# A change to a kernel

A Trainium2 kernel in Tile. Each change is traced through the code before it is run; then its result is given, and at the end why.

## The inputs

From the reference program:

~~~python
D_MODEL = 1024
BATCH = 1
SEQ = 512
DEPTH = 2
N_BRANCH = 4
MIX_W = D_MODEL // N_BRANCH
HEAD_DIM = 64
CONV_A_K = 31
NA_HEADS = MIX_W // HEAD_DIM
NA_ROWS = 8
NA_COLS = 16
GRID_W = 64
DIL_HEADS = MIX_W // HEAD_DIM
DIL_PAIRS = ((128, 1), (512, 4), (2048, 16))
SWA_Q_HEADS = MIX_W // HEAD_DIM
SWA_KV_HEADS = SWA_Q_HEADS // 2
SWA_WINDOW = 128
Q_BLOCK = 128
ROPE_THETA = 500000.0
ROPE_DIMS = HEAD_DIM // 4
D_FF = 2816
FFN_CONV_K = 3
EPS = 1e-6
NEG_INF = -1e30
IN_SIZES = (
    N_BRANCH * D_MODEL,
    2 * MIX_W,
    3 * NA_HEADS * HEAD_DIM,
    3 * DIL_HEADS * HEAD_DIM,
    SWA_Q_HEADS * HEAD_DIM,
    2 * SWA_KV_HEADS * HEAD_DIM,
)
N_IN = sum(IN_SIZES)
IN_SPLITS = [int(s) for s in np.cumsum(IN_SIZES)[:-1]]
kernel_name = 'hybrid_gated_parallel_encoder'
_drawn_inputs = setup_inputs
def setup_inputs(seed: int = 0) -> dict:
    key = jax.random.key(seed)
    ks = jax.random.split(key, 24)
    f32 = jnp.float32
    def nrm(k, shape, scale):
        return jax.random.normal(k, shape, f32) * scale
    def gain(k, shape):
        return 1.0 + 0.02 * jax.random.normal(k, shape, f32)
    return {
        'x': nrm(ks[0], (BATCH, SEQ, D_MODEL), 1.0),
        'g_mix': gain(ks[1], (DEPTH, D_MODEL)),
        'w_in': nrm(ks[2], (DEPTH, D_MODEL, N_IN), D_MODEL ** -0.5),
        'gate_b': nrm(ks[3], (DEPTH, N_BRANCH, D_MODEL), 0.01),
        'a_conv_w': nrm(ks[4], (DEPTH, CONV_A_K, MIX_W), CONV_A_K ** -0.5),
        'a_conv_b': nrm(ks[5], (DEPTH, MIX_W), 0.01),
        'a_ln_g': gain(ks[6], (DEPTH, MIX_W)),
        'a_ln_b': nrm(ks[7], (DEPTH, MIX_W), 0.01),
        'na_qn': gain(ks[8], (DEPTH, HEAD_DIM)),
        'na_kn': gain(ks[9], (DEPTH, HEAD_DIM)),
        'na_rpb': nrm(ks[10], (DEPTH, NA_HEADS, 2 * NA_ROWS - 1, 2 * NA_COLS - 1), 0.1),
        'dil_qn': gain(ks[11], (DEPTH, HEAD_DIM)),
        'dil_kn': gain(ks[12], (DEPTH, HEAD_DIM)),
        'swa_qn': gain(ks[13], (DEPTH, HEAD_DIM)),
        'swa_kn': gain(ks[14], (DEPTH, HEAD_DIM)),
        'swa_sink': nrm(ks[15], (DEPTH, SWA_Q_HEADS), 1.0),
        'w_branch': nrm(ks[16], (DEPTH, N_BRANCH, MIX_W, D_MODEL), MIX_W ** -0.5),
        'w_out': nrm(ks[17], (DEPTH, D_MODEL, D_MODEL), D_MODEL ** -0.5),
        'g_ffn': gain(ks[18], (DEPTH, D_MODEL)),
        'w_up': nrm(ks[19], (DEPTH, D_MODEL, 2 * D_FF), D_MODEL ** -0.5),
        'ffn_conv_w': nrm(ks[20], (DEPTH, FFN_CONV_K, 2 * D_FF), FFN_CONV_K ** -0.5),
        'ffn_conv_b': nrm(ks[21], (DEPTH, 2 * D_FF), 0.01),
        'w_down': nrm(ks[22], (DEPTH, D_FF, D_MODEL), D_FF ** -0.5),
    }
def setup_inputs(seed=0):
    import zlib
    import numpy as np
    out = dict(_drawn_inputs(seed))
    spreads = {}
    factors = {'g_mix': 4.214,
     'gate_b': 8.0,
     'a_conv_b': 5.786,
     'a_ln_g': 4.534,
     'a_ln_b': 8.0,
     'na_qn': 8.0,
     'na_kn': 8.0,
     'na_rpb': 5.194,
     'dil_qn': 8.0,
     'dil_kn': 8.0,
     'swa_qn': 8.0,
     'swa_kn': 8.0,
     'swa_sink': 8.0,
     'g_ffn': 2.801,
     'ffn_conv_b': 5.59}
    for name, (base, spread) in spreads.items():
        noise = np.random.default_rng([zlib.crc32(name.encode()), seed]).standard_normal(out[name].shape)
        drawn = base * np.exp(spread * noise) if base else spread * noise
        out[name] = __import__('jax').numpy.asarray(drawn.astype(out[name].dtype))
    for name, factor in factors.items():
        out[name] = (out[name] * factor).astype(out[name].dtype)
    return out
~~~

## The kernel

This version passes the check below. Parts that the changes do not touch are left out, as marked.

~~~python
from contextlib import ExitStack
from itertools import chain
import numpy as np
import concourse.bass as bass
from concourse import mybir
F32 = mybir.dt.float32
F32R = mybir.dt.float32r
I32 = mybir.dt.int32
AF = mybir.ActivationFunctionType
ALU = mybir.AluOpType
AX = mybir.AxisListType
PSUM = bass.MemoryType.PSUM
P = 128
L = 2
D = 1024
S = 512
KT = D // P
NB = S // P
DFF = 2816
# ... lines 20 to 26 stand in the diff
    for i, g in enumerate(SEVEN):
        for n, at in (('A11', 0), ('S3', 4), ('A22', 6), ('S2', 8), ('A12', 9), ('S1', 10), ('S4', 12)):
            slots[7 * i + at] = ('seven', g, n)
    steps = [w for g in range(SEVEN[0]) for w in whole(g)]
    after = [w for g in range(SEVEN[-1] + 1, NP2) for w in whole(g)]
    own = [slots[t] for t in sorted(slots)]
    late = [('held',) + w[1:] for w in after[:2]]
    own = own[:-4] + late[:1] + own[-4:-1] + late[1:] + own[-1:]
    return steps[:-2] + own[:1] + steps[-2:] + own[1:] + [('free',) + w[1:] for w in after[:2]] + after[2:]
UP_STEPS = up_steps()
GATE_STEPS = [('ga', 'A11'), ('ga', 'A12'), ('gb', 'A11'), ('gb', 'A12'), ('ga', 'S3'), ('ga', 'A22'), ('gb', 'S3'),
              ('gb', 'A22'), ('ga', 'S2'), ('ga', 'S1'), ('gb', 'S2'), ('gb', 'S1'), ('ga', 'S4'), ('gb', 'S4')]
MIX = (0, 1, 4, 5, 2, 3, 6, 7)
EARLY = (15, 16, 17, 18, 19, 20)
EPS = 1e-6
BIG = 1e30
EB = 4
LAG = 3
FIRST = 4000
_PAR = {}
_npar = 0
for _n, _w in (('g_mix', 8), ('g_ffn', 8), ('gate_b', 32), ('a_conv_w', 62), ('a_conv_b', 2), ('ln_g', 2),
# ... lines 49 to 52 left out
C_ID, C_ONE, C_COS, C_SIN, C_DIL, C_SWA = 0, 128, 136, 200, 264, 1160
NCST = 1544
NRES = C_DIL
WARM = 18
PHASE = 24
PHASES = [tuple(range(j, min(j + 2, NP2))) for j in range(0, NP2, 2)]
ORDER = (1, 2, 3, 0)
COL_A, COL_NA, COL_DIL, COL_SWA = 4096, 4608, 5376, 6144
def weight_units():
# ... lines 62 to 69 left out
    for n in ORDER[:3]:
        for d in range(8):
            units.append(('in_d', n * D + d * P, 1024))
# ... lines 73 to 78 left out
    for g in range(NP2):
        if g in SEVEN:
# ... lines 81 to 89 left out
def pack_weights(w_in, w_branch, w_out, w_up, w_down):
    out = np.empty((L, WLEN), np.float32)
    for l in range(L):
        off = 0
        for kind, a, n in UNITS:
# ... lines 95 to 103 left out
            elif kind == 'quarter':
                g, r, c = a
                if g in ('ga', 'gb'):
                    src = w_in[l][:, ORDER[3] * D:(ORDER[3] + 1) * D].reshape(4, 2, P, 2, 2, 2, P)
# ... lines 108 to 175 left out
class Trunk:
# ... lines 177 to 180 left out
    def weights(self, upto, ahead=3000, parts=1, queue=None):
        nc = self.nc
        while self.w_emitted < min(upto, len(self.w_list)):
# ... lines 184 to 189 left out
            with self.tc.high_priority(offset=ahead):
                self.w_fast = (self.w_fast + 1) % 4 if n == 0 else 0
                if n == 0 and self.w_fast in (3, 0):
                    raw = self.fp.tile([P, 1024], F32, name="w_raw", tag="w_more", bufs=2)
                else:
                    raw = self.wpool.tile([P, 1024], F32, name="w_raw", tag="w_raw", bufs=2)
                hi = self.wpool.tile([P, 1024], F32R, name="w_hi", tag="w_hi", bufs=3)
                lo = self.wpool.tile([P, 1024], F32R, name="w_lo", tag="w_lo", bufs=3)
                src = pieces()
                n = sum(p.shape[1] for p in src)
                if len(src) == 1:
                    cut = [slice(i * n // parts, (i + 1) * n // parts) for i in range(parts)]
# ... lines 202 to 206 left out
                for i in range(parts):
                    s = slice(i * n // parts, (i + 1) * n // parts)
                    w = nc.scalar.activation(hi[:, s], raw[:, s], AF.Copy)
                    self.first_hi = self.first_hi or w
                    nc.vector.tensor_tensor(lo[:, s], raw[:, s], hi[:, s].bitcast(F32), ALU.subtract)
            self.w_ready.append((hi, lo))
# ... lines 213 to 217 left out
    def mm(self):
        return self.psum.tile([P, 512], F32, name="mm", tag="mm", bufs=4)
    def aux(self):
        return self.psum.tile([P, 512], F32, name="aux", tag="aux", bufs=4)
    def prod(self, ps, wh, wl, xh, xl, start, stop):
        mm = self.nc.tensor.matmul
        mm(ps, lhsT=wh, rhs=xh, start=start, stop=False)
        mm(ps, lhsT=wh, rhs=xl, start=False, stop=False)
        self.last_mm = mm(ps, lhsT=wl, rhs=xh, start=False, stop=stop)
# ... lines 227 to 233 left out
        return self.tc.high_priority(offset=FIRST)
    def block(self, ps):
        hi, lo = self.unit()
        for k in range(KT):
            s = slice(k * P, (k + 1) * P)
            self.prod(ps, hi[:, s], lo[:, s], self.Xh[k], self.Xl[k], k == 0, k == KT - 1)
            if k == KT // 2 - 1:
                self.tick()
    def rsqrt(self, pool, x, shape, y):
        self.newton(x, pool.tile(shape, I32, name="rs_i", tag="rs_i", bufs=2),
                    pool.tile(shape, F32, name="rs_q", tag="rs_q", bufs=2), y)
    def newton(self, x, ii, q, y):
        v = self.nc.vector
        v.tensor_single_scalar(ii, x.bitcast(I32), 1, ALU.logical_shift_right)
        v.tensor_scalar(y.bitcast(I32), ii, -1.0, float(0x5f3759df), ALU.mult, ALU.add)
        for _ in range(3):
            v.scalar_tensor_tensor(q, y, -0.5, y, ALU.mult, ALU.mult)
            v.tensor_tensor(q, q, x, ALU.mult)
            v.scalar_tensor_tensor(y, q, 1.5, y, ALU.add, ALU.mult)
    def par(self, name, i, rows=slice(None)):
        c = _PAR[name] + i
        return self.prm[rows, c:c + 1]
    def start_norm(self, g):
        self.gains = lambda d: self.par(g, d)
        self.sqacc = self.norm.tile([P, S + PHASE], F32, name="sqacc", tag="RB", bufs=1)[:, :S]
        self.Xh, self.Xl = [], []
    def norm_tile(self, d, xn, pool, lead=False):
        nc = self.nc
        g = self.gains(d)
        xh = self.xpool.tile([P, S], F32R, name=f"xh{d}", tag=f"xh{d}", bufs=1)
        xl = self.xpool.tile([P, S], F32R, name=f"xl{d}", tag=f"xl{d}", bufs=1)
        if lead:
            nc.vector.tensor_scalar(xh[:, :256], xn[:, :256], g, None, ALU.mult)
            nc.scalar.activation(xh[:, 256:], xn[:, 256:], AF.Copy, scale=g)
        else:
            nc.scalar.activation(xh, xn, AF.Copy, scale=g)
        nc.vector.scalar_tensor_tensor(xl, xn, g, xh.bitcast(F32), ALU.mult, ALU.subtract)
        self.Xh.append(xh)
        self.Xl.append(xl)
        if d == 0:
            with self.tc.issue_after(self.first_hi.ins):
                nc.scalar.activation(self.sqacc, xn, AF.Square)
        else:
            sq = pool.tile([P, S], F32, name="sq", tag=self.sq_tag, bufs=2)
            nc.scalar.activation(sq, xn, AF.Square)
            nc.vector.tensor_tensor(self.sqacc, self.sqacc, sq, ALU.add)
    def broadcast_norm(self):
        nc = self.nc
# ... lines 282 to 302 stand in the diff
        nc = self.nc
        sqacc = self.sqacc
        self.rstd = self.norm.tile([P, NB], F32, name="rstd", tag="rstd", bufs=2)
        rstd = self.rstd
        def work():
            for _ in range(delay):
                yield
            ps = self.mm()
            for b in range(NB):
                nc.tensor.matmul(ps[:, b:b + 1], lhsT=sqacc[:, b * P:(b + 1) * P],
                                 rhs=self.cst[:, C_ONE:C_ONE + 1], start=True, stop=True)
            with self.first():
                v = self.norm.tile([P, NB], F32, name="ms", tag="ms", bufs=2)
                nc.vector.tensor_scalar(v, ps[:, 0:NB], 1.0 / D, EPS, ALU.mult, ALU.add)
                self.rsqrt(self.norm, v, [P, NB], rstd)
            row = self.dram.tile([S], F32, name="row", tag="row", bufs=2)
            nc.gpsimd.dma_start(row.rearrange("(p b) -> p b", p=P), rstd)
            for _ in range(mid):
                yield
            raw = self.scratch()
            nc.gpsimd.dma_start(raw, row.unsqueeze(0).broadcast_to([P, S]))
            for _ in range(later):
                yield
            self.RB = self.norm.tile([P, S + PHASE], F32, name="RB", tag="RB", bufs=1)[:, :S]
            nc.scalar.activation(self.RB.rearrange("q (b p) -> q b p", b=NB),
                                 raw.rearrange("q (p b) -> q b p", b=NB), AF.Copy)
            yield
        self.side.append(work())
    def glu(self):
        nc = self.nc
        for j in range(2):
# ... lines 334 to 336 left out
            ps = self.mm()
            self.block(ps)
            t = self.gp.tile([P, S], F32, name="t1", tag="t1", bufs=2)
            nc.vector.tensor_tensor(t, ps, self.RB, ALU.mult)
            th = self.gp.tile([P, S], F32, name="th", tag="th", bufs=3)
            nc.scalar.activation(th, t, AF.Tanh, scale=0.5)
            self.tick()
            ps = self.mm()
            self.block(ps)
            a = self.gp.tile([P, S], F32, name="t1", tag="t1", bufs=2)
            nc.vector.scalar_tensor_tensor(a, ps, 0.5, self.RB, ALU.mult, ALU.mult)
# ... lines 348 to 350 left out
    def conv(self):
# ... lines 352 to 354 left out
        for j in range(2):
            u = self.glu_u[j]
            acc = self.gp.tile([P, 542], F32, name="cv", tag="cv", bufs=4)[:, :S]
            w = lambda t: self.par('a_conv_w', j * 31 + t)
            v.tensor_scalar(acc, u[:, 0:S], w(0), self.par('a_conv_b', j), ALU.mult, ALU.add)
            for t in range(1, 31):
                self.after_mm(v.scalar_tensor_tensor(acc, u[:, t:t + S], w(t), acc, ALU.mult, ALU.add))
                if t % 5 != 2:
                    yield
            accs.append(acc)
        while not self.closing:
            yield
        mv = self.norm.tile([P, NB, 2], F32, name="mv", tag="mv", bufs=1)
        st = self.norm.tile([P, NB, 6], F32, name="bst", tag="bst", bufs=1)
        pss = []
        for h in range(2):
            ps = self.mm()
            for b in range(2):
                for j in range(2):
                    tb = 2 * h + b
                    nc.tensor.transpose(out=ps[:, (b * 2 + j) * P:(b * 2 + j + 1) * P],
                                        in_=accs[j][:, tb * P:(tb + 1) * P], identity=self.ident)
# ... lines 377 to 379 left out
            pss.append(ps)
        ve = self.norm.tile([P, NB], F32, name="ms", tag="ms", bufs=2)
        v.tensor_scalar(ve, mv[:, :, 1], 1.0, EPS, ALU.mult, ALU.add)
        r = self.norm.tile([P, NB], F32, name="rln", tag="rln", bufs=1)
        self.rsqrt(self.norm, ve, [P, NB], r)
        yield
# ... lines 386 to 413 left out
    def token_major(self, evac, banks=None):
        pss = [(banks or self.mm)() for _ in range(NB)]
        mm = self.nc.tensor.matmul
# ... lines 417 to 421 left out
        for k in range(KT - 2):
            if k % 2 == 0:
                hi, lo = self.unit()
# ... lines 425 to 427 left out
        hi, lo = self.unit()
# ... lines 429 to 437 left out
    def qk_stats(self, Q, nq, nk, rope):
# ... lines 439 to 441 left out
        ss = self.ap.tile([P, NB, 16], F32, name="ss", tag="ss", bufs=2)[:, :, :8]
# ... lines 443 to 468 left out
    def qk_norm(self, Q, nq, nk, gcol):
# ... lines 470 to 473 left out
        halves = (slice(0, 64), slice(64, 128))
# ... lines 475 to 487 left out
        steps = [[] for _ in range(4)]
# ... lines 489 to 539 left out
    def project_v(self, Vn, Vd):
        vn = self.ap.tile([P, 2, 2, 4, P], F32R, name="pt", tag="pt", bufs=2)
        turn = self.dram.tile([S // 8, 8, 4 * P], F32, name="turn", tag="turn", bufs=1)
# ... lines 543 to 580 left out
    def beside(self, g):
        done = []
        def work():
            yield from g
            done.append(True)
# ... lines 586 to 590 left out
    def attention(self, kind, V, yi):
# ... lines 592 to 654 left out
        def values(h, hf):
# ... lines 656 to 661 left out
            for n, (kb, qs) in enumerate(kbs):
# ... lines 663 to 674 left out
            with self.first():
                nc.scalar.activation(tmp, po[64:128, :256], AF.Copy)
                v.tensor_tensor(rows, two(po[0:64, :256]), two(tmp), ALU.add)
                v.tensor_tensor(rows, two(po[0:64, 256:]), rows, ALU.add)
            if h % 2 == 1 and hf == 1:
# ... lines 680 to 684 left out
                nc.scalar.activation(oh, s_, AF.Copy)
                v.tensor_tensor(ol, s_, oh.bitcast(F32), ALU.subtract)
        items = [(h, i) for h in range(4) for i in pairs[0] + pairs[1]]
        es, n = {}, len(items)
        for t in range(n + LAG + 2):
# ... lines 690 to 698 left out
            yield 'free' if t == n - 2 else None
    def gates(self, n, blocks=range(8)):
# ... lines 701 to 705 left out
        for d in blocks:
            ps = self.mm()
            self.block(ps)
            t1 = self.gp.tile([P, S], F32, name="t1", tag="t1", bufs=2)
            v.tensor_tensor(t1, ps, self.RB, ALU.mult)
            th = self.gp.tile([P, S], F32, name="th", tag="th", bufs=3)
            nc.scalar.activation(th, t1, AF.Tanh, scale=0.5, bias=self.gbh[:, n * 8 + d:n * 8 + d + 1])
# ... lines 713 to 721 left out
    def gate_forms(self):
# ... lines 723 to 725 left out
        def work():
            xs = []
            def load(j):
                x = self.op.tile([P, 1024], F32, name="xf", tag=f"mh{j}", bufs=1)
                for e in range(2):
                    self.paced(nc.gpsimd.dma_start(x[:, e * S:(e + 1) * S], self.xres[2 * j + e]))
                xs.append(x)
            load(0)
            yield
            for j in range(4):
                x = xs[j]
                if j < 3:
                    load(j + 1)
                for e in range(2):
                    s = slice(e * S, (e + 1) * S)
                    nc.scalar.activation(x[:, s], x[:, s], AF.Copy, scale=self.par('g_mix', 2 * j + e))
                yield
                b11, b12, b21, b22 = (x[:, n * 256:(n + 1) * 256] for n in range(4))
                t = self.op.tile([P, 1024], F32, name="forms", tag=f"ml{j % 2}", bufs=1)
                t1, t2, t3, t4 = (t[:, n * 256:(n + 1) * 256] for n in range(4))
                v.tensor_tensor(t3, b12, b22, ALU.subtract)
# ... lines 747 to 753 stand in the diff
                yield
        self.side.append(work())
    def gate_x(self, n, j):
        form = {'S1': 0, 'S2': 1, 'S3': 2, 'A22': 3}.get(n)
        if form is not None:
            return [t[:, form * 256:(form + 1) * 256] for t in self.gforms[j]]
        k, h = {'A11': (0, 0), 'A12': (1, 0), 'S4': (1, 1)}[n]
        return [t[2 * j + k][:, h * 256:(h + 1) * 256] for t in (self.Xh, self.Xl)]
    def gate_unit(self, g, n):
        b = g, {'S3': 'B', 'A22': 'B', 'A12': 'C'}.get(n, 'A')
        start = n in ('S3', 'A11', 'A12')
        if start:
            self.banks[b] = self.mm() if n == 'A12' else self.aux()
        ps = self.banks[b]
        hi, lo = self.unit()
        for e in range(2):
            o = ps[:, e * 256:(e + 1) * 256]
            for j in range(4):
                s = slice((2 * j + e) * P, (2 * j + e + 1) * P)
                xh, xl = self.gate_x(n, j)
                for i, (w, x) in enumerate(((hi, xh), (hi, xl), (lo, xh))):
# ... lines 775 to 778 left out
    def gate_done(self, g, n, ps):
        nc = self.nc
        v = nc.vector
        if n in ('A11', 'S3', 'S2'):
            tag, bufs = ("th", 3) if n == 'S2' else ("t1", 2) if n == 'A11' else ("xn", 2)
            t = self.svs[g, n] = (self.op if n == 'S3' else self.gp).tile([P, S], F32, name="sv", tag=tag, bufs=bufs)
            with self.first():
                nc.scalar.activation(t, ps, AF.Copy)
        if n == 'S2':
            r, h = 1, 0
            v.tensor_tensor(t, self.banks[g, 'B'], t, ALU.subtract)
# ... lines 790 to 792 left out
        elif n == 'S1':
            r, h, t = 1, 1, self.svs[g, 'S3']
            with self.first():
                v.tensor_tensor(t, t, ps, ALU.subtract)
# ... lines 797 to 801 left out
        cols = slice(h * 256, (h + 1) * 256)
        half = self.RB[:, cols].unsqueeze(1).broadcast_to([P, 2, 256])
        v.tensor_tensor(two(t), two(ps if n == 'S4' else t), half, ALU.mult)
        for e in range(2):
# ... lines 806 to 812 left out
            nc.scalar.activation(self.ths[d][:, cols], t[:, e * 256:(e + 1) * 256], AF.Tanh, scale=0.5,
                                 bias=self.gbh[:, c:c + 1])
    def last_gate(self):
        self.banks, self.svs, self.ths = {}, {}, [None] * 8
        self.MH = [None] * 8
        for i, (g, n) in enumerate(GATE_STEPS):
            self.gate_unit(g, n)
            if i in (11, 13):
                bu = self.unit()
                for q, d in enumerate(MIX[:4] if i == 11 else MIX[4:]):
                    self.branch(ORDER[3], d, bu, self.ths[d], q)
    def branch(self, n, d, bu, th, q=None):
        nc = self.nc
        v = nc.vector
        while self.Y[n] is None:
            self.tick()
        yh, yl = self.Y[n]
        q = d % 4 if q is None else q
        ps = self.mm()
        for k in range(2):
            s = slice((q * 2 + k) * P, (q * 2 + k + 1) * P)
# ... lines 834 to 840 left out
        t = self.gp.tile([P, S], F32, name="t1", tag="t1", bufs=2)
        v.scalar_tensor_tensor(t, th, 1.0, ps, ALU.add, ALU.mult)
        (v if n == ORDER[3] or n == ORDER[2] and d >= 4 else nc.gpsimd).tensor_tensor(m, m, t, ALU.add)
        if n == ORDER[3]:
# ... lines 845 to 847 left out
            nc.scalar.activation(mh, m, AF.Copy, scale=0.5)
            v.scalar_tensor_tensor(ml, m, 0.5, mh.bitcast(F32), ALU.mult, ALU.subtract)
            self.MH[d] = mh, ml
    def tick(self):
        for g in list(self.side):
            with self.tc.issue_after(self.last_mm.ins):
                r = next(g, 'end')
            if r == 'end':
                self.side.remove(g)
            if r in ('end', 'free') and g is self.head:
                self.head = None
                self.activate()
        self.served += self.pace
        while self.slow and self.served >= 0:
            us = next(self.slow[0], None)
            if us is None:
# ... lines 864 to 866 left out
        return bool(self.side)
    def activate(self):
        if self.head is None and self.waiting:
            self.head = self.waiting.pop(0)
            self.side.append(self.head)
# ... lines 872 to 874 left out
    def finish(self, g):
        while g in self.side or g in self.waiting:
            self.tick()
    def load_res(self, d, pool, tag="xr"):
        xr = pool.tile([P, S], F32, name="xr", tag=tag, bufs=2 if tag == "xr" else 1)
        self.nc.sync.dma_start(xr, self.xres[d])
        return xr
    def update(self, d, ps, pool, xr=None):
        nc = self.nc
        xr = xr or self.load_res(d, pool)
        xn = pool.tile([P, S], F32, name="xn", tag="xn", bufs=2)
# ... lines 886 to 923 stand in the diff
            return [t[:, form * 256:(form + 1) * 256] for t in self.forms[j]]
        k, h = {'A11': (0, 0), 'A12': (1, 0), 'S4': (1, 1)}[n]
        return [t[2 * j + k][:, h * 256:(h + 1) * 256] for t in (self.Xh, self.Xl)]
    def seven(self, g, n):
        nc = self.nc
        v = nc.vector
# ... lines 930 to 932 left out
        if start:
            st[bank] = self.mm() if bank == 'C' else self.aux()
        ps = st[bank]
        hi, lo = self.unit()
        for e in range(2):
            o = ps[:, e * 256:(e + 1) * 256]
            for j in range(4):
                s = slice((2 * j + e) * P, (2 * j + e + 1) * P)
                xh, xl = self.seven_x(n, j)
                for i, (w, x) in enumerate(((hi, xh), (hi, xl), (lo, xh))):
# ... lines 943 to 948 left out
        half = lambda h: self.RB[:, h * 256:(h + 1) * 256].unsqueeze(1).broadcast_to([P, 2, 256])
        place = lambda r, h: self.U[1 - r][:, :, 1 + h * 256:257 + h * 256]
        tags = {'A11': 0, 'S3': 2, 'S2': 4}
        if n in tags:
            st[n] = self.fp.tile([P, S], F32, name="sv", tag=f"e{tags[n] + g % 2}", bufs=1)
            with self.first():
                nc.scalar.activation(st[n], ps, AF.Copy)
        if n == 'S2':
            t = st['S2']
            v.tensor_tensor(t, st['B'], t, ALU.subtract)
# ... lines 959 to 962 left out
            v.tensor_tensor(place(0, 0), two(t), half(0), ALU.mult)
        elif n == 'S1':
            t = st['S3']
            with self.first():
                v.tensor_tensor(t, t, ps, ALU.subtract)
            v.tensor_tensor(place(1, 1), two(t), half(1), ALU.mult)
# ... lines 969 to 974 stand in the diff
    def conv_part(self, i, s):
        nc = self.nc
        v = nc.vector
        c = i + s * NF
        u = self.U[s][:, i % 2]
        y = self.fp.tile([P, S], F32, name=f"cy{s}", tag=f"cy{s}", bufs=2)
        w = lambda t: self.par('ffn_conv_w', c * 3 + t)
        nc.scalar.activation(y, u[:, 1:513], AF.Identity, scale=w(1), bias=self.par('ffn_conv_b', c))
        v.scalar_tensor_tensor(y, u[:, 0:512], w(0), y, ALU.mult, ALU.add)
        v.scalar_tensor_tensor(y, u[:, 2:514], w(2), y, ALU.mult, ALU.add)
        if s == 0:
            si = self.fp.tile([P, S], F32, name="fth", tag="fth", bufs=2)
# ... lines 987 to 991 left out
        if i % 2 == 0:
            self.fpair = self.fp.tile([P, 1024], F32, name="f", tag=f"fp{i // 2}", bufs=1)
# ... lines 994 to 998 left out
    def ffn(self, l, last):
        nc = self.nc
        v = nc.vector
        self.U = []
        for i in range(2):
            u = self.conv_tile(f"U{i}")
            nc.gpsimd.memset(u[:, :, 0:1], 0.0)
# ... lines 1006 to 1012 stand in the diff
            if kind == 'seven':
                self.seven(a, b)
                continue
            if kind == 'free':
                ps = held.pop((a, b))
            else:
                ps = self.mm()
                self.block(ps)
                self.tick()
            if kind == 'held':
                held[a, b] = ps
            else:
                v.tensor_tensor(self.U[b][:, a % 2, 1:513], ps, self.RB, ALU.mult)
# ... lines 1026 to 1031 left out
    def turn_res(self, d):
        nc = self.nc
        xr = self.fp.tile([P, S], F32, name="xr", tag="xr", bufs=2)
        nc.sync.dma_start(xr, self.xres[d])
        xn = self.fp.tile([P, S], F32, name="xn", tag="xn", bufs=2)
        nc.vector.transpose(xn, xr)
        rows = self.resT.rearrange("(i a) c -> a i c", a=32)
        for q in range(4):
            nc.sync.dma_start(rows[:, :, d * P + 32 * q:d * P + 32 * q + 32],
                              xn[32 * q:32 * q + 32].rearrange("a (i b) -> a i b", b=32))
# ... lines 1042 to 1055 left out
    def seven_unit(self, l, g, n):
        nc = self.nc
        q = lambda r, c: self.quarters[l][g, r - 1, c - 1]
        if n[0] == 'A':
            if n == 'A11':
                pool, tag = (self.op, "chain") if g in ('ga', 'gb') else (self.fp, "w_more")
                raw = pool.tile([P, 1024], F32, name="chain", tag=tag, bufs=2)
            else:
                raw = self.wpool.tile([P, 1024], F32, name="w_raw", tag="w_raw", bufs=2)
            nc.sync.dma_start(raw, q(int(n[1]), int(n[2])))
            self.raws[g, n] = raw
        else:
            raw = self.raws[g, 'A22' if n == 'S1' else 'A11']
        hi = self.wpool.tile([P, 1024], F32R, name="w_hi", tag="w_hi", bufs=3)
        lo = self.wpool.tile([P, 1024], F32R, name="w_lo", tag="w_lo", bufs=3)
        nc.scalar.activation(hi, raw, AF.Copy)
        nc.vector.tensor_tensor(lo, raw, hi.bitcast(F32), ALU.subtract)
# ... lines 1073 to 1075 left out
        return hi, lo
    def weight_sums(self, l):
        add = lambda *a, **k: self.paced(self.nc.gpsimd.dma_start(*a, **k))
# ... lines 1079 to 1087 left out
        b11, b12, b21, b22 = range(4)
        for d, s in ((s3, b12), (s1, b11)):
            for part, t, src in items:
                add(part(t, d), part(src, s))
                yield 9
        for d, s in ((s3, b11), (s1, b21)):
            for part, t, src in items:
                add(part(t, d), part(src, s), accum_op=ALU.add)
                yield 9
        for d, b, s in ((s2, s3, b21), (s4, s2, b22)):
            for part, t, src in items:
                add(part(t, d), part(t, b))
                yield 9
            for part, t, src in items:
                add(part(t, d), part(src, s), accum_op=ALU.add)
                yield 9
    def pair_tags(self, j):
        x = [f"x{n}{d}" for d in range(KT) for n in 'hl']
        late = [(f"lt{n // 2}", n % 2) for n in range(10)]
        hi = [f"fh{2 * j}", f"fh{2 * j + 1}"] if j < len(EARLY) else x[2 * (j - len(EARLY)):][:2]
        lo = ["lo", "lo"] if j == 0 else [(f"fp{j - 1}", 0), (f"fp{j - 1}", 1)]
        a = (["e0", "e1"], ["e2", "e3"], ["e4", "e5"], late[0:2], late[2:4], late[4:6],
             ["xr", "xr"], ["xn", "xn"], ["cy0", "cy0"], ["cy1", "cy1"], x[10:12])[j]
        s4 = (late[6:8], late[8:10], ["e6", "e7"], x[12:14], x[14:16], ["t3", "t2"])[j // 2]
        return hi + lo + a + s4
    def conv_tile(self, tag):
        shape = [P, 2, 514 + 56 * (tag == 'U1')] if tag[0] == 'U' else [P, S]
        return self.fp.tile(shape, F32, name=tag, tag=tag, bufs=1 if tag[0] == 'U' else 2)
    def split_pair(self, F, j, got):
        nc = self.nc
        v = nc.vector
        fi, fk = F[2 * j:2 * j + 2]
        def tile(t):
# ... lines 1121 to 1129 stand in the diff
        if j % 2 == 0:
            got['b'] = [tile(t) for t in tags[6:]]
        lo, hi = slice(0, 256), slice(256, 512)
        bh, bl = (t[:, (lo, hi)[j % 2]] for t in got['b'])
        a = self.fp.tile([P, S], F32, name="sum", tag="xr" if j < len(EARLY) else "fth", bufs=2)
        def split(h, l, x):
            nc.scalar.activation(h, x, AF.Copy)
            v.tensor_tensor(l, x, h.bitcast(F32), ALU.subtract)
        v.tensor_tensor(a[:, lo], fi[:, hi], fk[:, hi], ALU.subtract)
        v.tensor_tensor(fi[:, hi], fi[:, lo], fi[:, hi], ALU.subtract)
        v.tensor_tensor(a[:, hi], a[:, lo], fi[:, lo], ALU.subtract)
# ... lines 1141 to 1143 left out
        v.tensor_tensor(fk[:, lo], fk[:, lo], a[:, hi], ALU.add)
        split(bh, bl, fk[:, lo])
# ... lines 1146 to 1148 left out
    def down(self, F, last):
        nc = self.nc
        v = nc.vector
        mm = nc.tensor.matmul
        def prod(ps, x, w, c, start, stop, again=False):
            cols = slice(c * S, (c + 1) * S)
            mm(ps, lhsT=x[0], rhs=w[0][:, cols], start=start, stop=False, skip_group_check=again)
            mm(ps, lhsT=x[0], rhs=w[1][:, cols], start=False, stop=False, skip_group_check=again)
            self.last_mm = mm(ps, lhsT=x[1], rhs=w[0][:, cols], start=False, stop=stop, skip_group_check=again)
        got, todo = self.got, list(range(len(EARLY), NP2))
        A, B = ([self.mm() for _ in range(2)] for _ in range(2))
        E, C = ([self.aux() for _ in range(2)] for _ in range(2))
# ... lines 1161 to 1169 left out
        xt = {(b, 0): us[b // 2][:, b % 2, :S] for b in range(NB)}
        xt.update({(b, 1): self.conv_tile(f"cy{b % 2}") for b in range(NB)})
        if last:
            for b, h in ((2, 0), (3, 0), (0, 0), (1, 0), (2, 1), (3, 1), (0, 1), (1, 1)):
                nc.sync.dma_start(xt[b, h], self.resT[b * P:(b + 1) * P, h * S:(h + 1) * S])
            u = [self.fp.tile([P, S], F32, name="xn", tag="xn", bufs=2) for _ in range(2)]
        else:
            u = [xt[2, 1], xt[3, 1]]
            xr = [self.load_res(d, self.fp, f"e{d}" if d < 6 else "xr") for d in range(KT)]
        def add(t, x):
            v.tensor_tensor(t, t, x, ALU.add)
        for b in range(2):
            nc.scalar.activation(u[b], A[b], AF.Copy)
        for b in range(2):
            add(u[b], B[b])
        def less(t, x):
            v.tensor_tensor(t, t, x, ALU.subtract)
        for b in range(2):
# ... lines 1188 to 1191 left out
            else:
                v.tensor_tensor(t, u[b], C[b], ALU.add)
                v.tensor_tensor(t, E[b], t, ALU.subtract)
# ... lines 1195 to 1200 left out
        for banks, x, n, h in ((A, 'a12', 0, 1), (E, 'a22', 0, 0), (C, 's4', 2, 1)):
            whole = len(PHASES) - 2 * (banks is C)
            for js in PHASES[:whole]:
                w = self.unit()
                for e, j in enumerate(js):
                    for b in range(2):
                        prod(banks[b], got[j][x][b], w, e, False, j == NP2 - 1, True)
                if banks is C and not last and js[0] < 4:
                    for d in js:
                        self.update(d, self.turn_back(xt, d), self.fp, xr[d])
            ws = [(js, self.unit()) for js in PHASES[whole:]]
            for b in range(2):
                for js, w in ws:
                    for e, j in enumerate(js):
                        prod(banks[b], got[j][x][b], w, e, False, j == NP2 - 1, True)
                t = xt[n + b, h]
                if last or banks is C:
                    with self.first():
                        add(t, banks[b])
                elif banks is E:
                    v.tensor_tensor(t, banks[b], u[b], ALU.subtract)
                else:
                    nc.scalar.activation(t, banks[b], AF.Copy)
                if last:
                    self.store(xt, n + b, h)
        def rest():
            for d in range(4, KT):
                self.update(d, self.turn_back(xt, d), self.fp, xr[d])
                if d % 2 == 1:
                    yield
        if not last:
            self.side.append(rest())
    def turn_back(self, xt, d):
        ps = self.mm()
        for b in range(NB):
            self.nc.tensor.transpose(out=ps[:, b * P:(b + 1) * P],
                                     in_=xt[b, d // 4][:, d % 4 * P:(d % 4 + 1) * P], identity=self.ident)
# ... lines 1238 to 1240 left out
    def run(self):
        nc, tc = self.nc, self.tc
        with ExitStack() as st:
            pool = lambda name, **k: st.enter_context(tc.tile_pool(name=name, bufs=1, **k))
            self.const = pool("const")
            self.xpool = pool("xparts")
            self.wpool = pool("weights")
            self.norm = pool("norm")
            self.psum = pool("psum", space=PSUM)
# ... lines 1250 to 1256 stand in the diff
                    src = self.W[l, off:off + n * P].rearrange("(p c) -> p c", p=P)
                    off += n * P
                    if kind == 'quad':
                        quads.append(src)
                    elif kind == 'quarter':
                        quarters[a] = src
                    elif kind == 'up':
# ... lines 1264 to 1266 left out
                    else:
                        if kind == 'out' and a == 0:
                            for i, (g, s) in enumerate(GATE_STEPS):
# ... lines 1270 to 1273 left out
                for kind, a, b in UP_STEPS:
                    if kind == 'seven':
                        self.w_list.append((kind, (l, a, b)))
                    elif kind != 'free':
# ... lines 1278 to 1286 left out
            self.side, self.slow, self.waiting, self.head = [], [], [], None
            self.pace = self.served = 0.0
            self.cst = self.const.tile([P, NRES], F32, name="cst", tag="cst", bufs=1)
            self.ident = self.cst[:, C_ID:C_ID + P]
            self.prm = self.const.tile([P, NPAR], F32, name="prm", tag="prm", bufs=1)
            warm = self.const.tile([P, 1], F32, name="warm", tag="warm", bufs=1)
            with tc.tile_pool(name="first", bufs=1, reuse_waits="tile") as first:
# ... lines 1294 to 1296 left out
                ps = self.aux()
# ... lines 1298 to 1303 left out
                for d in range(KT):
                    if d == 0:
                        xn = x0[:, KT:]
                        for s in (slice(0, KT + 256), slice(KT + 256, KT + S)):
                            nc.sync.dma_start(x0[:, s], self.X0[:, s])
                    else:
                        xn = first.tile([P, S], F32, name="xn", tag="xn", bufs=7)
                        nc.sync.dma_start(xn, self.xT[d - 1])
# ... lines 1312 to 1314 left out
                    self.norm_tile(d, xn, first, d == 0)
                    if d in (1, 3):
                        self.weights(2 + d // 2, 0)
                    if d == 2:
                        nc.sync.dma_start(self.prm, self.PAR[0])
                nc.sync.dma_start(self.cst, self.CST[:, :NRES])
                self.finish_norm(7, 10)
# ... lines 1322 to 1327 stand in the diff
    def layer(self, l):
        tc = self.tc
        last = l == L - 1
        self.Y, self.mixed, self.MH, self.glu_u = [None] * 4, [], [], []
        with tc.tile_pool(name="gate", bufs=1, reuse_waits="tile") as self.gp:
            with tc.tile_pool(name="attn", bufs=1, reuse_waits="tile") as self.ap:
                self.scratch = lambda: self.gp.tile([P, S], F32, name="raw", tag="t1", bufs=2)
                pss = self.token_major(None, self.aux) if l == 0 else self.early
                Q = self.new_Q()
                for b in range(NB):
                    self.evac_q(Q)(b, pss[b])
# ... lines 1339 to 1355 left out
                self.side.append(self.conv())
                V = self.new_V()
                Q = self.project_swa(V)
                ready = self.beside(self.qk_stats(Q, 4, 2, 2))
                swa = chain(ready, self.qk_norm(Q, 4, 2, 4), self.attention('swa', V, 3))
                self.queue(swa)
                self.pace = 3.6
                for n in ORDER[:2]:
# ... lines 1364 to 1369 stand in the diff
                self.gates(ORDER[2], range(4, 8))
                self.finish(forms)
                self.closing = True
                self.last_gate()
# ... lines 1374 to 1382 stand in the diff
                                ws.append(self.unit())
                            hi, lo = ws[e]
                            for i in range(k0, k1):
                                k = MIX[i]
                                s = slice(k * P, (k + 1) * P)
# ... lines 1388 to 1394 stand in the diff
            self.resT = self.dram.tile([S, D], F32, name="resT", tag="resT", bufs=1)
        with tc.tile_pool(name="ffn", bufs=1, reuse_waits="tile") as self.fp:
            self.scratch = lambda: self.fp.tile([P, S], F32, name="raw", tag="cy0", bufs=2)
# ... lines 1398 to 1403 stand in the diff
            self.sq_tag = "fth"
            self.start_norm('g_mix')
# ... lines 1406 to 1411 stand in the diff
        nc = self.nc
        gb = self.const.tile([P, 32], F32, name="gbh", tag="gbh", bufs=2)
        o = _PAR['gate_b']
        nc.vector.tensor_scalar(gb, self.prm[:, o:o + 32], 0.5, None, ALU.mult)
        self.gbh = gb
        o = _PAR['qkg']
# ... lines 1418 to 1424 left out
        for t in range(4):
            g = self.prm[:, o + 16 * t:o + 16 * t + 16].unsqueeze(1).broadcast_to([P, NB, 16])
            for c0, lst, nm in ((C_COS, self.rope_c, 'rc'), (C_SIN, self.rope_s, 'rs')):
                r = self.const.tile([P, NB, 16], F32, name=f"{nm}{t}", tag=f"{nm}{t}", bufs=1)
                nc.vector.tensor_tensor(r, self.cst[:, c0:c0 + 64].rearrange("p (b e) -> p b e", b=NB), g, ALU.mult)
                lst.append(r)
def kernel(**inputs):
# ... lines 1432 to 1445 left out
    out = nc.dram_tensor("out", (S, D), F32, kind="ExternalOutput").ap()
# ... lines 1447 to 1449 left out
    return np.asarray(r.results[0]["out"]).reshape(1, S, D)
~~~

## The check

Each version is built for the chip and then run in the instruction-level simulator with its race detector on. The run must end, and the outputs must be finite and agree with the reference within bounds. A version can fail by a data race, a semaphore race, a deadlock, NaN or inf, wrong values, a read of memory that it has not written, or a refusal by the build. The simulator fills memory that was never written with NaN and refuses most reads of bytes that still belong to an earlier tile. Tile gives a tile its slot at its first write; tiles of one tag take their slots in the order in which the code first writes them, while other ready work may be reordered; a deadlock over slots is found when the kernel is built.

## Change 1, to the kernel above

~~~diff
--- before.py
+++ after.py
@@ -20,7 +20,7 @@
 NF = DFF // P
 NP2 = NF // 2
 CHUNK = 4
-SEVEN = (2, 3, 4, 5, 6, 7)
+SEVEN = (1, 2, 3, 4, 5, 6, 7)
 def up_steps():
     whole = lambda g: [('whole', 2 * g + i, s) for i in range(2) for s in range(2)]
     slots = {}
@@ -282,21 +282,29 @@
         v = nc.vector
         sqacc = self.sqacc
         def work():
-            tile = lambda n, t, dt: self.fp.tile([P, S], dt, name=n, tag=t, bufs=1)
-            one, hi, lo = (tile(n, t, F32R) for n, t in (("one", "e0"), ("sqh", "e1"), ("sql", "e2")))
-            v.memset(one[:, :P].bitcast(F32), 1.0)
+            yield
+            one, dg = (self.fp.tile([P, S], F32, name=n, tag=t, bufs=1) for n, t in (("one", "e0"), ("dg", "e1")))
+            v.memset(one[:, :P], 1.0)
+            ps = self.aux()
+            for b in range(NB):
+                nc.tensor.matmul(ps[:, b:b + 1], lhsT=sqacc[:, b * P:(b + 1) * P],
+                                 rhs=self.cst[:, C_ONE:C_ONE + 1], start=True, stop=True)
             with self.first():
-                nc.scalar.activation(hi, sqacc, AF.Copy)
-                v.tensor_tensor(lo, sqacc, hi.bitcast(F32), ALU.subtract)
+                ms = self.norm.tile([P, NB], F32, name="ms", tag="ms", bufs=2)
+                v.tensor_scalar(ms, ps[:, 0:NB], 1.0 / D, EPS, ALU.mult, ALU.add)
+                r = self.norm.tile([P, NB], F32, name="rstd", tag="rstd", bufs=2)
+                self.rsqrt(self.norm, ms, [P, NB], r)
+                for b in range(NB):
+                    nc.scalar.activation(dg[:, b * P:(b + 1) * P], self.ident, AF.Copy, scale=r[:, b:b + 1])
+            yield
             yield
             ps = self.aux()
-            for x in (hi, lo):
-                nc.tensor.matmul(ps, lhsT=one[:, :P], rhs=x, start=x is hi, stop=x is lo)
-            ms, q = (tile(n, t, F32) for n, t in (("ms", "e3"), ("rs_q", "e5")))
+            for b in range(NB):
+                nc.tensor.matmul(ps[:, b * P:(b + 1) * P], lhsT=one[:, :P], rhs=dg[:, b * P:(b + 1) * P], start=True,
+                                 stop=True)
             self.RB = self.norm.tile([P, S + PHASE], F32, name="RB", tag="RB", bufs=1)[:, :S]
             with self.first():
-                v.tensor_scalar(ms, ps, 1.0 / D, EPS, ALU.mult, ALU.add)
-                self.newton(ms, tile("rs_i", "e4", I32), q, self.RB)
+                nc.scalar.activation(self.RB, ps, AF.Copy)
             yield
         self.side.append(work())
     def finish_norm(self, delay, later=0, mid=0):
@@ -747,7 +755,7 @@
                 v.tensor_tensor(t1, b11, b12, ALU.subtract)
                 v.tensor_tensor(t2, t3, b11, ALU.subtract)
                 v.tensor_tensor(t4, b21, t2, ALU.add)
-                hi, lo = (self.op.tile([P, 1024], F32R, name="form", tag=f"gf{2 * j + n}", bufs=1) for n in range(2))
+                hi, lo = (self.formp.tile([P, 1024], F32R, name="form", tag=f"gf{2 * j + n}", bufs=1) for n in range(2))
                 nc.scalar.activation(hi, t, AF.Copy)
                 v.tensor_tensor(lo, t, hi.bitcast(F32), ALU.subtract)
                 self.gforms.append((hi, lo))
@@ -886,38 +894,26 @@
         nc.vector.tensor_tensor(xn, ps, xr, ALU.add)
         nc.sync.dma_start(self.xnew[d], xn)
         self.norm_tile(d, xn, pool)
+        return xn
     def new_res(self):
         return [self.dram.tile([P, S], F32, name=f"res{d}", tag=f"res{d}", bufs=2) for d in range(KT)]
-    def seven_forms(self):
+    def ffn_form(self, j, xs):
         nc = self.nc
         v = nc.vector
-        self.forms = []
-        tags = [f"lt{n}" for n in range(5)] + ["fp8", "fp9", "fp10"]
-        xs = []
-        for j in range(4):
-            x = self.fp.tile([P, 1024], F32, name="xf", tag=f"fp{2 + j}", bufs=1)
-            for e in range(2):
-                nc.gpsimd.dma_start(x[:, e * S:(e + 1) * S], self.xres[2 * j + e])
-            xs.append(x)
-        def work():
-            for j, x in enumerate(xs):
-                for e in range(2):
-                    s = slice(e * S, (e + 1) * S)
-                    nc.scalar.activation(x[:, s], x[:, s], AF.Copy, scale=self.par('g_ffn', 2 * j + e))
-                yield
-                b11, b12, b21, b22 = (x[:, n * 256:(n + 1) * 256] for n in range(4))
-                t = self.fp.tile([P, 1024], F32, name="forms", tag=f"fp{6 + j % 2}", bufs=1)
-                t1, t2, t3, t4 = (t[:, n * 256:(n + 1) * 256] for n in range(4))
-                v.tensor_tensor(t3, b12, b22, ALU.subtract)
-                v.tensor_tensor(t1, b11, b12, ALU.subtract)
-                v.tensor_tensor(t2, t3, b11, ALU.subtract)
-                v.tensor_tensor(t4, b21, t2, ALU.add)
-                hi, lo = (self.fp.tile([P, 1024], F32R, name="form", tag=tags[2 * j + n], bufs=1) for n in range(2))
-                nc.scalar.activation(hi, t, AF.Copy)
-                v.tensor_tensor(lo, t, hi.bitcast(F32), ALU.subtract)
-                self.forms.append((hi, lo))
-                yield
-        self.side.append(work())
+        x = self.op.tile([P, 1024], F32, name="xg", tag="xg", bufs=1)
+        for e in range(2):
+            nc.scalar.activation(x[:, e * S:(e + 1) * S], xs[e], AF.Copy, scale=self.par('g_ffn', 2 * j + e))
+        b11, b12, b21, b22 = (x[:, n * 256:(n + 1) * 256] for n in range(4))
+        t = self.op.tile([P, 1024], F32, name="forms", tag="forms", bufs=1)
+        t1, t2, t3, t4 = (t[:, n * 256:(n + 1) * 256] for n in range(4))
+        v.tensor_tensor(t3, b12, b22, ALU.subtract)
+        v.tensor_tensor(t1, b11, b12, ALU.subtract)
+        v.tensor_tensor(t2, t3, b11, ALU.subtract)
+        v.tensor_tensor(t4, b21, t2, ALU.add)
+        hi, lo = (self.formp.tile([P, 1024], F32R, name="form", tag=f"gf{2 * j + n}", bufs=1) for n in range(2))
+        nc.scalar.activation(hi, t, AF.Copy)
+        v.tensor_tensor(lo, t, hi.bitcast(F32), ALU.subtract)
+        self.forms.append((hi, lo))
     def seven_x(self, n, j):
         form = {'S1': 0, 'S2': 1, 'S3': 2, 'A22': 3}.get(n)
         if form is not None:
@@ -969,6 +965,8 @@
             for i in range(2):
                 self.conv_part(2 * g + i, 0)
         elif n == 'S4':
+            if g == SEVEN[-1]:
+                self.fp2 = self.right("late")
             v.tensor_tensor(place(0, 1), two(ps), half(1), ALU.mult)
             for i in range(2):
                 self.conv_part(2 * g + i, 1)
@@ -1006,7 +1004,6 @@
             nc.gpsimd.memset(u[:, :, 513:514], 0.0)
             self.U.append(u)
         self.F, self.got, self.silus, self.sevens, self.last = [], {}, {}, {}, last
-        self.seven_forms()
         held = {}
         self.pace = 0.0
         for kind, a, b in UP_STEPS:
@@ -1121,9 +1118,10 @@
             if isinstance(t, tuple):
                 t, n = t
                 if n == 0:
-                    self.halves[t] = self.fp.tile([P, 1024], F32R, name=f"p{t}", tag=t, bufs=1)
+                    pool = self.fp2 if t[:2] == "lt" else self.fp
+                    self.halves[t] = pool.tile([P, 1024], F32R, name=f"p{t}", tag=t, bufs=1)
                 return self.halves[t][:, n * S:(n + 1) * S]
-            pool = self.xpool if t[:2] in ("xh", "xl") else self.fp
+            pool = self.xpool if t[:2] in ("xh", "xl") else self.fp2 if t[:2] in ("fh", "t2", "t3") else self.fp
             return pool.tile([P, S], F32R, name=f"p{t}", tag=t, bufs=2 if t in ("lo", "xr", "xn", "cy0", "cy1") else 1)
         tags = self.pair_tags(j)
         ih, kh, il, kl, ah, al = (tile(t) for t in tags[:6])
@@ -1250,7 +1248,7 @@
             self.dram = pool("dram", space=bass.MemoryType.DRAM)
             self.w_list = []
             self.quads, self.sums, self.all_quads, self.quarters = [], [], [], []
-            self.halves, self.raws = {}, {}
+            self.halves, self.raws, self.side_pool = {}, {}, None
             for l in range(L):
                 off, quads, quarters, ups, mixing = 0, [], {}, {}, []
                 for kind, a, n in UNITS:
@@ -1322,6 +1320,13 @@
             self.xres = [self.X0[:, KT:]] + [self.xT[d] for d in range(KT - 1)]
             for l in range(L):
                 self.layer(l)
+    def right(self, name=None):
+        if self.side_pool:
+            self.side_pool.__exit__(None, None, None)
+            self.side_pool = None
+        if name:
+            self.side_pool = self.tc.tile_pool(name=name, bufs=1, side="right", reuse_waits="tile")
+            return self.side_pool.__enter__()
     def load_prm(self, l):
         self.prm = self.const.tile([P, NPAR], F32, name="prm", tag="prm", bufs=1)
         self.nc.sync.dma_start(self.prm, self.PAR[l])
@@ -1364,6 +1369,7 @@
                     self.gates(n)
                 self.gates(ORDER[2], range(4))
                 self.finish(swa)
+            self.formp = self.right("forms")
             with tc.tile_pool(name="outp", bufs=1, reuse_waits="tile") as self.op:
                 self.gate_forms()
                 forms = self.side[-1]
@@ -1374,9 +1380,10 @@
                 self.pace = 0.0
                 self.xnew = self.new_res()
                 self.start_norm('g_ffn')
+                self.forms = []
                 for d in range(0, KT, 2):
                     cuts = (0, KT - 2, KT) if d == 0 else (0, KT)
-                    pss, ws = [self.mm(), self.mm()], []
+                    pss, ws, new = [self.mm(), self.mm()], [], []
                     for k0, k1 in zip(cuts, cuts[1:]):
                         for e in range(2):
                             if k0 == 0:
@@ -1388,7 +1395,8 @@
                                 self.prod(pss[e], hi[:, s], lo[:, s], self.MH[k][0], self.MH[k][1], i == 0,
                                           i == KT - 1)
                             if k1 == KT:
-                                self.update(d + e, pss[e], self.op)
+                                new.append(self.update(d + e, pss[e], self.op))
+                    self.ffn_form(d // 2, new)
                 self.xres = self.xnew
                 self.broadcast_norm()
         if last:
@@ -1398,6 +1406,7 @@
             F = self.ffn(l, last)
             if last:
                 self.down(F, True)
+                self.right()
                 return
             self.load_prm(l + 1)
             self.xnew = self.new_res()
@@ -1406,6 +1415,7 @@
             self.down(F, False)
             self.finish_norm(5, 8, 4)
             self.early = self.token_major(None, self.aux)
+            self.right()
             self.xres = self.xnew
             self.sq_tag = "sq"
     def derive_params(self):
~~~

### Trace

1. The hunks in order.
- `SEVEN` gains group 1. `UP_STEPS`, the packed units and `quarters` follow it, and the `e{tags[n] + g % 2}` tags see g = 1 first.
- `broadcast_norm`: new arithmetic. It uses fp tags `e0` and `e1`, norm `ms`, `rstd`, `rs_i`, `rs_q`, two `aux` banks, and a different count of `yield`.
- `gate_forms`: the `gf0` to `gf7` tiles move to `self.formp`.
- `update` returns `xn`; `seven_forms` becomes `ffn_form` (op tags `xg`, `forms`; formp `gf*`).
- `seven`: at the last S4 it opens `self.fp2`.
- `ffn`: the `self.seven_forms()` call goes.
- `split_pair`: `lt`, `fh`, `t2`, `t3` come from `fp2`.
- `run`, `right`: right-side pools, opened and closed by hand.
- `layer`: opens "forms", collects `new`, calls `ffn_form`, and closes the pool at the end.

2. `SEVEN`. `steps` is `whole(0)`, four entries; `own` has 7×7 = 49 slots plus two held ones; `after` is groups 8, 9, 10, twelve entries. The list starts (whole 0,0), (whole 0,1), A11 of g=1, (whole 1,0), (whole 1,1). Slot positions: g=1 takes 0, 4, 6, 8, 9, 10, 12, and g=2 takes 7, 11, 13, 15, 16, 17, 19. There is no clash, since residues mod 7 are 0, 4, 6, 1, 2, 3, 5, all distinct. The last slot is 6·7+12 = 54, S4 of g=7. The order is well formed.

3. `broadcast_norm` arithmetic. `ps[:, b]` is the sum over partitions of `sqacc` for token block b, because the lhsT is `sqacc[:, b*P:(b+1)*P]` and the rhs is a ones column. Each column is one matmul with `start=True`, nothing accumulates across them, and the Trainium skill's PSUM page says a clear drops bits and not data. `r` is [P, 4]; `dg` block b is the identity scaled per partition; ones times that diagonal gives r of each token on all rows. The whole `ps` is written before the `RB` copy, and `one[:, :P]` is memset before use. `ident` lies in columns 0 to 127 of `cst`, and `C_ONE` = 128 is below `NRES` = 264. Operands are legal for matmul and activation. The values are right.

4. `broadcast_norm` timing. The generator now runs: `yield`; the column sums and `dg`; `yield`; `yield`; then `self.RB = ...` and the copy. The attribute `self.RB` changes in the fourth resumption. Formerly there was one `yield` before it, so the second resumption set it. Who reads `self.RB` before the fourth?

5. Counting resumptions. `self.broadcast_norm()` is the last line of the `outp` block. After it come `if last:` with `resT`, the `ffn` pool, `scratch`, and `self.ffn(l, last)`; the printed lines there hold no `tick`. In `ffn` the first entry is (whole, 0, 0): `self.block(ps)` ticks once at `k == KT // 2 - 1`, then `self.tick()` ticks again. A tick does `next(g, 'end')` once per generator. So two resumptions have happened: the first ended at the opening `yield`, the second built `dg`. Next runs `v.tensor_tensor(self.U[b][:, a % 2, 1:513], ps, self.RB, ALU.mult)`. At that line `self.RB` is still the object that the mixing half of the layer used.
Step (whole, 0, 1) gives ticks three and four, so its product uses the new tile. Only the first step is affected. The unseen bodies (`unit`, `first`, the hidden part of `weights`) are not guessed at.

6. What that old tile is. `start_norm('g_ffn')` made `self.sqacc = self.norm.tile([P, S + PHASE], ..., tag="RB", bufs=1)`, the same tag and the one slot. So `sqacc` gets its slot at its first write only once the old `RB` tile is released, and release depends on every accessor, the multiply of step 5 included. That multiply comes later in the code than `sqacc`'s first write. Is it only a stale value, or does a cycle close?

7. Following the cycle. `sqacc`'s first write is `nc.scalar.activation(self.sqacc, xn, AF.Square)` for d = 0, which reads `xn` of d = 0. In `update`, `xn = pool.tile(..., tag="xn", bufs=2)`: d = 0 and d = 1 take the two slots, and d = 2 must wait for a release of d = 0's tile, one of whose readers is that Square. Then:
- Square of d = 0 waits for the old `RB` slot;
- the old `RB` waits for the multiply of (whole, 0, 0);
- that multiply waits for its `ps`, whose `block` runs `self.Xh[k]` for k = 0 to 7;
- `Xh[2]` is written from `xn` of d = 2;
- `xn` of d = 2 waits for the release of d = 0's tile, hence for the Square.
The chain closes on itself. No reordering helps, since each edge is a data or slot dependency, with `bufs=1` and `bufs=2` fixed. It arises in layer 0 already.

8. `gate_forms` and `ffn_form`. The `gf*` tags are written by the gate work first; `ffn_form(0)` writes `gf0` and `gf1` again after `last_gate` has issued all its reads, and `self.finish(forms)` ran earlier. `xs` holds the returned `xn` tiles of d and d+1, both live in two slots, and `new` keeps no read beyond the pair. Reading `xn` with gain `g_ffn` in place of DRAM copies gives the same forms, and `xg`, `t` are full [P, 1024]. This closes on its data.

9. `e0`, `e1` reuse: `one` and `dg` are read by the broadcast matmuls in resumption four, within (whole, 0, 1). A11 of g=1 takes `e1` after it in code order. That order is sound.

10. `fp2`. It opens at S4 of g = 7, the last `own` entry, after the last `seven_x` read of `self.forms` by issue in `seven`. The calls of `split_pair` are left out, so whether one precedes the opening is not settled. `right()` at the end of the layer closes the pool. Total SBUF space cannot be formed from the printed lines.

11. Weighing. The finding of steps 5 to 7 is certain on every schedule: two extra `yield`s move the `RB` assignment from the second tick to the fourth, and the first up-projection multiply keeps the old `RB` tile alive past `sqacc`, which needs its only slot. A wrong value at that multiply would need the schedule to exist first. A space refusal or a premature `split_pair` is only possible. The forecast is that the build finds a slot deadlock.

Verdict before the run: it deadlocks (chance of passing: 4 in 100).

### Result

The version deadlocked.

~~~text
DeadlockException: Deadlock detected!
Tile prm_7252 (needed by I-7253, InstDMACopy from kernel.py::1332) is waiting for a slot of tag 'prm' (without tag= or offset=, a tile's tag is its name) of pool 'const' (bufs=1); all of that tag's slots are held by prm_73.
Tile sqacc_4381 (needed by I-4447, InstActivation from kernel.py::275) is waiting for a slot of tag 'RB' of pool 'norm' (bufs=1); all of that tag's slots are held by RB_663.
Tile sq_4561 (needed by I-4562, InstActivation from kernel.py::278) is waiting for a slot of tag 'sq' (without tag= or offset=, a tile's tag is its name) of pool 'outp' (bufs=2); all of that tag's slots are held by sq_4463, sq_4519.
Tile xr_4706 (needed by I-4707, InstDMACopy from kernel.py::888) is waiting for a slot of tag 'xr' (without tag= or offset=, a tile's tag is its name) of pool 'outp' (bufs=2); all of that tag's slots are held by xr_4608, xr_4650.
Tile xn_4610 (needed by I-4611, InstTensorTensor from kernel.py::894) is waiting for a slot of tag 'xn' (without tag= or offset=, a tile's tag is its name) of pool 'outp' (bufs=2); all of that tag's slots are held by xn_4440, xn_4554.
Tile w_raw_5003 (needed by I-5004, InstDMACopy from kernel.py::1062) is waiting for a slot of tag 'w_raw' (without tag= or offset=, a tile's tag is its name) of pool 'weights' (bufs=2); all of that tag's slots are held by w_raw_4896, w_raw_4929.
Tile mm_4783 (needed by I-4790, InstMatmult from kernel.py::224) is waiting for a slot of tag 'mm' (without tag= or offset=, a tile's tag is its name) of pool 'psum' (bufs=4); all of that tag's slots are held by mm_4576, mm_4577, mm_4674, mm_4675.
If the tiles on a line above must be live at the same time, raise bufs= for their tag or give some of them another tag.
  line 1457, in kernel: with _tile.TileContext(nc) as tc:
~~~

## Trying a fix

Steps 5 to 7 found this fault: sqacc_4381 waits for RB_663, kept by the first up-projection multiply, while sq_4561, xn_4610, xr_4706 and the mm and w_raw lines queue behind it. The repair must assign and write the new `RB` by the second tick.

~~~diff
--- before.py
+++ after.py
@@ -283,5 +283,4 @@
         sqacc = self.sqacc
         def work():
-            yield
             one, dg = (self.fp.tile([P, S], F32, name=n, tag=t, bufs=1) for n, t in (("one", "e0"), ("dg", "e1")))
             v.memset(one[:, :P], 1.0)
@@ -297,5 +296,4 @@
                 for b in range(NB):
                     nc.scalar.activation(dg[:, b * P:(b + 1) * P], self.ident, AF.Copy, scale=r[:, b:b + 1])
-            yield
             yield
             ps = self.aux()
~~~

The first tick issues the sums and the diagonal, and the second writes the new `RB` before the first multiply reads it. The old tile then has no reader after `sqacc`, in either layer. The sums need only finished updates, so their earlier place on the tensor queue closes no cycle. The space of the right-side pools and a left-out call before `fp2` opens stay unproven, but a pass is more likely than not. Chance of passing: 77 in 100.

The patched version passed the check.

The run confirms that the cycle over the `RB` slot is gone and nothing behind it fails; the patched version was not run on a chip. The patch cures the fault. It gives up the opening tick and one of the two between `dg` and its matmuls. The cause's "must assign and write the new `RB` by the second tick" is too strong: by the printed code, a `held` and a `free` step could instead postpone the first multiply until after the fourth tick. The two deletions were tested only together.

## Why change 1 failed

The deciding rule comes from the code and the message: a tag with one slot passes to the next tile only when the last reader of the earlier tile is done. No tile may therefore have a reader that depends on its successor in that slot. Before the change this held, because two resumptions were enough to set `self.RB`, and the first up step ticks twice before its multiply.

On a chip. The build stops while the instructions are being ordered, so no program exists and nothing reaches a chip.

The trace in hindsight. The forecast was right. Steps 5 and 6 decided it: two ticks before the first multiply against four needed, with `sqacc` and the old `RB` sharing one slot.

Step 7 is false in one link: "`xn` of d = 2 waits for the release of d = 0's tile". The Square of d = 1 writes `sq`, not `sqacc`, so d = 1's slot is released and d = 2 and d = 3 use it in turn. The `sq` slots run out at d = 3, so xn_4554 is held beside xn_4440, which the Square of d = 0 holds, and the waiting xn_4610 is likely d = 4. The missing operand is then `Xh[4]`, not `Xh[2]`. The cycle still closes.

Step 10 left the order of `fp2` and the space open; the patched version keeps both and passes.

To carry over. When a side generator that assigns an attribute gains `yield`s, count the ticks before each reader of that attribute. If a reader of the old tile depends on a later tile that can only take the old tile's slot, the build deadlocks. If it does not, the reader gets the old value.
